# A change to a kernel

A Trainium2 kernel in raw Bass. Each change is traced through the code before it is run; then its result is given, and at the end why.

## The inputs

From the reference program:

~~~python
D_MODEL = 2048
BATCH = 1
SEQ = 256
DEPTH = 1
ATTN_WIDTH = D_MODEL // 2
ATTN_HEAD_DIM = 128
N_ATTN_HEADS = ATTN_WIDTH // ATTN_HEAD_DIM
SSM_WIDTH = D_MODEL - ATTN_WIDTH
SSM_HEAD_DIM = 64
N_SSM_HEADS = SSM_WIDTH // SSM_HEAD_DIM
N_SSM_GROUPS = 2
SSM_HEADS_PER_GROUP = N_SSM_HEADS // N_SSM_GROUPS
D_STATE = 128
SSM_CONV = 4
SSM_CHUNK = 256
SSM_CONV_CH = SSM_WIDTH + 2 * N_SSM_GROUPS * D_STATE
MOBA_BLOCK = 256
MOBA_TOPK = 3
MOBA_Q_CHUNK = 32
REL_BUCKETS = 32
REL_MAX_DIST = 128
FFN_DIM = 5632
FFN_CONV = 3
IN_COLS = 3 * ATTN_WIDTH + 2 * SSM_WIDTH + 2 * N_SSM_GROUPS * D_STATE + N_SSM_HEADS
EPS = 1e-6
D_MIX = D_MODEL
D_RWKV = D_MIX // 2
RWKV_HEAD = 64
RWKV_HEADS = D_RWKV // RWKV_HEAD
D_POOL = D_MIX - D_RWKV
POOL_WINDOWS = (2, 4, 8, 16)
N_POOL_GROUPS = len(POOL_WINDOWS)
POOL_GROUP = D_POOL // N_POOL_GROUPS
DECAY_LORA = max(32, int(round(1.8 * D_RWKV ** 0.5 / 32)) * 32)
AAA_LORA = max(32, int(round(1.8 * D_RWKV ** 0.5 / 32)) * 32)
def setup_inputs(seed=0):
    out = dict(first_inputs(seed))
    for name, value in second_inputs(seed + 1).items():
        if name != "x":
            out[name + "_2"] = value
    return out
def setup_inputs(seed=0):
    import zlib
    import numpy as np
    out = dict(_drawn_inputs(seed))
    spreads = {}
    factors = {'b_ada': 3.378,
     'norm_mix_g': 2.854,
     'attn_norm_g': 4.889,
     'conv_ssm_b': 8.0,
     'd_skip': 21.514,
     'ssm_norm_g': 4.38,
     'norm_ffn_g': 3.214,
     'conv_ffn_b': 8.0,
     'b_ada_2': 3.534,
     'w2_2': 2.808,
     'a0_2': 5.474,
     'ln_x_w_2': 5.15,
     'ln_x_b_2': 33.223,
     'pool_b_2': 21.428,
     'conv_b_2': 8.0,
     'pool_scale_2': 3.737,
     'norm2_g_2': 3.203}
    for name, (base, spread) in spreads.items():
        noise = np.random.default_rng([zlib.crc32(name.encode()), seed]).standard_normal(out[name].shape)
        drawn = base * np.exp(spread * noise) if base else spread * noise
        out[name] = jnp.asarray(drawn.astype(out[name].dtype))
    for name, factor in factors.items():
        out[name] = (out[name] * factor).astype(out[name].dtype)
    return out
~~~

## The kernel

This version passes the check below. Parts that the changes do not touch are left out, as marked.

~~~python
from contextlib import ExitStack
import numpy as np
import concourse.bass as bass
from concourse import mybir
F32 = mybir.dt.float32
F32R = mybir.dt.float32r
ALU = mybir.AluOpType
ACT = mybir.ActivationFunctionType
AX_X = mybir.AxisListType.X
P = 128
D = 2048
T = 256
KT = D // P
WIDTH = 1024
HT = WIDTH // P
# ... lines 16 to 32 left out
UNIT = 2048
# ... lines 34 to 56 left out
def slot_of(i, u0):
    return (u0 + i) % 4
# ... lines 59 to 87 left out
        return (i // (2 << m) == j // (2 << m)) & (i % (2 << m) >= (1 << m)) & (j % (2 << m) < (1 << m))
    def within(m):
        return np.where(i < CHUNK, m[:, :CHUNK], m[:, CHUNK:])
    put("low0", within(level(0)))
    put("up0", within(level(0).T))
    put("lev", np.concatenate([within(level(m)) for m in range(1, 6)], 1))
    put("strict_low", within(j < i))
    strict, incl = within(i < j), within(i <= j)
    put("mask3", np.concatenate([incl, strict, incl], 1))
    put("ident64", within(i == j))
    put("tri", i <= np.arange(T)[None, :])
    put("scan", np.broadcast_to(np.arange(T)[None, :] % CHUNK != 0, (P, T)))
    pos = np.arange(1, T + 1, dtype=np.float32)
    put("recip", np.broadcast_to(np.concatenate([1 / np.minimum(pos, w) for w in (2, 4, 8, 16)])[None], (P, 1024)))
    return c
def bucket_runs():
    d = np.arange(T)
    half = BUCKETS // 2
    large = half + (np.log(np.maximum(d, half).astype(np.float32) / half) / np.float32(np.log(MAX_DIST / half))
                    * half).astype(np.int32)
    b = np.where(d < half, d, np.minimum(large, BUCKETS - 1))
    return [(k, int(d[b == k][0]), int(d[b == k][-1])) for k in range(BUCKETS) if (b == k).any()]
class Steps:
    def __init__(self, eng, sem):
        self.eng, self.sem, self.off, self.k = eng, sem, 0, 0
    def add(self, ins):
        ins.then_inc(self.sem, 1)
        self.k += 1
    def settle(self):
        self.eng.wait_ge(self.sem, self.off + self.k)
    def link(self, ins):
        self.add(ins)
        self.settle()
def build_program(nc, a, out):
    with ExitStack() as ctx:
        def sem(name):
            return ctx.enter_context(nc.semaphore(name))
        def sb(stack, name, shape, dt=F32):
            return stack.enter_context(nc.sbuf_tensor(name, shape, dt))
# ... lines 127 to 133 stand in the diff
            rk_a = sb(under, "rk_a", [P, 4, T])
            y_raw = sb(under, "y_raw", [P, 4, T])
# ... lines 136 to 141 stand in the diff
        gain = sb(ctx, "gain", [P, KT])
        half_shift = sb(ctx, "half_shift", [P, 1])
        ident = sb(ctx, "ident", [P, P])
        ones = sb(ctx, "ones", [P, P])
# ... lines 146 to 152 stand in the diff
            first_raw = sb(s, "first_raw", [P, 4, D])
        with ExitStack() as s:
            hid_hi = sb(s, "hid_hi", [P, 2 * FFN_A, T], F32R)
# ... lines 156 to 162 stand in the diff
                logit_b = sb(under, "logit_b", [P, 4, 384])
                prob_t_b = sb(under, "prob_t_b", [P, 4, 384])
            xbc = sb(s, "xbc", [P, 12, T])
            z_ssm = sb(s, "z_ssm", [P, HT, T])
            qk = sb(s, "qk", [P, 16, T])
            v_tok = sb(s, "v_tok", [P, 2, WIDTH])
            tri = sb(s, "tri", [P, T])
            bias_row = sb(s, "bias_row", [HEADS, 384])
            relb = sb(s, "relb", [HEADS, BUCKETS])
# ... lines 172 to 178 stand in the diff
            with ExitStack() as t:
                dtcs = sb(t, "dtcs", [SSM_HEADS, 2, T])
# ... lines 181 to 187 stand in the diff
            rkv_b = sb(s, "rkv_b", [P, 6, T])
            v_a = sb(s, "v_a", [P, 2, T])
            wa_in = sb(s, "wa_in", [P, T])
            g_in = sb(s, "g_in", [P, 2, T])
            mu1 = sb(s, "mu1", [P, 27])
            ka1 = sb(s, "ka1", [P, HT])
            lora_g = sb(s, "lora_g", [P, 2, 2, P])
            wcon = sb(s, "wcon", [P, CCOL["tri"] - CCOL["head64"]])
            tmp_b = sb(s, "tmp_b", [P, 4, T])
            with ExitStack() as t:
                pool_w = sb(t, "pool_w", [P, 2, 4, T])
                pool_t2 = sb(t, "pool_t2", [P, HT, T])
                pool_t = sb(t, "pool_t", [P, HT, T])
                recip = sb(t, "recip", [P, 4, T])
                u_pool = sb(t, "u_pool", [P, HT, T])
            with ExitStack() as t:
                wk = [sb(t, f"wk{i}", [P, 6, T]) for i in range(2)]
                ar = [sb(t, f"ar{i}", [P, 2, T]) for i in range(2)]
                mats = [sb(t, f"mats{i}", [P, 4, 3, CHUNK]) for i in range(2)]
                n_low = [sb(t, f"n_low{i}", [P, 4, CHUNK]) for i in range(2)]
                inv = [sb(t, f"inv{i}", [P, 4, CHUNK]) for i in range(2)]
                inv_t = [sb(t, f"inv_t{i}", [P, 4, CHUNK]) for i in range(2)]
# ... lines 210 to 216 stand in the diff
        wtmp = [tmp, tmp_b]
        x_kept = nc.dram_tensor("x_kept", [P, KT, T], F32, kind="Internal")
        scratch = nc.dram_tensor("bias_rows", [HEADS, 384], F32, kind="Internal")
        w_loaded = [sem(f"w_loaded{i}") for i in range(4)]
        ada_loaded = [sem(f"ada_loaded{i}") for i in range(2)]
        par_in, c_in, c2_in, x_in, relb_in = sem("par_in"), sem("c_in"), sem("c2_in"), sem("x_in"), sem("relb_in")
        hi_ready, lo_ready = sem("hi_ready"), sem("lo_ready")
        units_used = sem("units_used")
        act_evac, dve_evac = sem("act_evac"), sem("dve_evac")
        ada_done, c_ready = sem("ada_done"), sem("c_ready")
        first_loaded = [sem(f"first_loaded{i}") for i in range(4)]
        dve_step = sem("dve_step")
        sq_ready, sq_used, var_ready, root_ready, rstd_ready = (
            sem("sq_ready"), sem("sq_used"), sem("var_ready"), sem("root_ready"), sem("rstd_ready"))
        n_t, n_hi, n_lo = sem("n_t"), sem("n_hi"), sem("n_lo")
        x_ready = sem("x_normed")
        hid_tap, hid_silu, hid_prod, hid_hi_s, hid_lo_s = (
            sem("hid_tap"), sem("hid_silu"), sem("hid_prod"), sem("hid_hi_ready"), sem("hid_lo_ready"))
        down_evac = sem("down_evac")
        stored = sem("stored")
        con_in, wkv_con_in, pool_in = sem("con_in"), sem("wkv_con_in"), sem("pool_in")
        bias_built, bias_out, bias_in = sem("bias_built"), sem("bias_out"), [sem(f"bias_in{b}") for b in range(2)]
        lora_wa_in, lora_g_in, x_out = sem("lora_wa_in"), sem("lora_g_in"), sem("x_out")
        x_back = [sem(f"x_back{i}") for i in range(3)]
        def pcol(name, j=0, n=1, rows=P):
            return par[0:rows, PCOL[name] + j:PCOL[name] + j + n]
        def at(t3, j):
            return t3[:, bass.ds(j, 1), :].rearrange("p a t -> p (a t)")
        def col(t2, j):
            return t2[:, bass.ds(j, 1)]
        def pc(name, j):
            return par[:, bass.ds(PCOL[name] + j, 1)]
        made = {}
        def S(name):
            if name not in made:
                made[name] = sem(name)
            return made[name]
        STATS = [16, 4, 4, 8, 16, 16, 16, 16, 16]
        sq_base = [sum(STATS[:i]) for i in range(len(STATS) + 1)]
        N_H1, N_SSM, N_ATT, N_F1, N_H2, N_POOL, N_RWKV, N_F2 = 0, 16, 24, 32, 48, 64, 72, 80
        def first_pair(q):
            return (SHIFT_M, SCALE_M)[q % 2] + q // 2
        def ada_after(pairs, i):
# ... lines 260 to 274 left out
        block = ctx.enter_context(nc.Block())
        @block.sync
        def _(sp):
            def load_w(u, slot, first=False):
                if not first:
                    sp.wait_ge(units_used, u - 1)
                src = a["w_stream"][bass.ds(u, 1)].rearrange("a p n -> p (a n)")
                sp.dma_start(w_raw[:, slot], src).then_inc(w_loaded[slot], 16)
# ... lines 283 to 366 left out
        def ssm_head(pe, mm, h):
# ... lines 368 to 372 left out
            mm(ps[rows, 1 + j % 2, 0:T], x_tok[:, 0, xs], lm[:, h % 4, 0:T], start=True, stop=False)
            mm(ps[rows, 1 + j % 2, P:T], x_tok[:, 1, xs], lm[:, h % 4, T:384], start=False,
# ... lines 375 to 397 left out
        def wkv_pe(pe, mm, pair, i):
# ... lines 399 to 416 left out
            for s, g, b in both:
                pe.wait_ge(S("kk_sq"), g + 1)
                mm(ps[:, b + 1, T:512], head64, wtmp[s][:, 3], start=True, stop=True).then_inc(S("kk_sum"), 1)
            pair(*units[2])
            pair(*units[3])
            for s, g, b in both:
                pe.wait_ge(S("rk"), g + 1)
                pe.wait_ge(S("v_tok"), g + 1)
                mm(ps[:, b + 2, 0:T], head64, wtmp[s][:, 3], start=True, stop=True).then_inc(S("rk_sum"), 1)
# ... lines 426 to 446 left out
            for m in range(5):
                for s, g, b in both:
                    NL = by_chunk(wtmp[s][:, 0])
# ... lines 450 to 477 left out
                for s, g, b in both:
                    YT = by_chunk(wtmp[s][:, 2])
# ... lines 480 to 490 left out
            for q in range(4):
                t, p = q // 2, slice(64 * (q % 2), 64 * (q % 2) + 64)
                tt = slice(64 * q, 64 * q + 64)
                for s, g, b in both:
                    if q == 0:
                        pe.wait_ge(S("inverted"), g + 1)
                        pe.wait_ge(S("mv"), g + 1)
# ... lines 498 to 526 left out
                for k, src, n in ((0, u_tok[s], 0), (1, tok[s][:, 2], 2)):
                    for t in range(2):
                        for h, p in enumerate(HALVES):
                            for e, rows in enumerate(HALVES):
                                last = mm(ps[rows, b + h, T + t * 64:T + t * 64 + 64], src[p, t, rows],
                                          mats[s][p, 2 * e + t, n, :], start=k == 0 and t == 0, stop=k == 1 and t == 1,
                                          skip_group_check=True)
                last.then_inc(S("y_mm"), 1)
            for s, g, b in both:
                pe.wait_ge(S("y"), g + 1)
                mm(ps[:, b + 1, 0:T], head64, wk[s][:, 0], start=True, stop=True).then_inc(S("y_sum"), 1)
            pe.wait_ge(lora_g_in, 16 * i + 16)
            for s, g, b in both:
                mm(ps[:, b + 2, 0:T], lora_g[:, s, 0, :], g_in[:, 0], start=True, stop=False)
                mm(ps[:, b + 2, 0:T], lora_g[0:32, s, 1, :], g_in[0:32, 1], start=False,
                   stop=True).then_inc(S("g_mm"), 1)
            for s, g, b in both:
                pe.wait_ge(S("y_sq"), g + 1)
                mm(ps[:, b + 1, T:512], head64, wtmp[s][:, 0], start=True, stop=True).then_inc(S("y_sq_sum"), 1)
            for u in units[6:]:
                pair(*u)
        @block.tensor
        def _(pe):
            mm = nc.tensor.matmul
            pe.nop().then_inc(units_used, 2)
            def stat(s, tiles=None, b=0):
                if s:
                    pe.wait_ge(var_ready, s)
                for k in tiles or range(STATS[s]):
                    q = sq_base[s] + k
                    pe.wait_ge(sq_ready, q + 1)
                    mm(bank(b), ones[:], tmp[:, q % 4], start=k == 0, stop=k == STATS[s] - 1).then_inc(sq_used, 1)
            def three(o, hi, lo, r_hi, r_lo, first, last, **kw):
                mm(o, hi, r_hi, start=first, stop=False, **kw)
                mm(o, hi, r_lo, start=False, stop=False, **kw)
                return mm(o, lo, r_hi, start=False, stop=last, **kw)
            def chunk(u0, e0, n0, kind, n_all=UNITS, i0=0):
                def body(c, par_):
                    pe.wait_ge(act_evac, c + (e0 + 1))
                    pe.wait_ge(dve_evac, c + (e0 + 1))
# ... lines 567 to 573 stand in the diff
                                last = three(bank(4 * par_ + i), w_h[:, w], w_l[:, w], h_hi[:, k], h_lo[:, k],
                                             k == 0, k == KT - 1)
                        elif kind == "cols":
                            for kk in range(4):
                                k = 4 * i + kk
                                for j in range(4):
                                    w = slice(kk * 512 + j * P, kk * 512 + j * P + P)
                                    last = three(bank(4 * par_ + j), w_h[:, w], w_l[:, w], h_hi[:, k],
                                                 h_lo[:, k], k == 0, k == KT - 1)
                        else:
                            for kk in range(4):
                                k = 4 * i + kk
                                w = slice(kk * 512, kk * 512 + 512)
                                for j in range(2):
                                    o, t = ps[:, 4 * par_ + j, :], slice(j * P, j * P + P)
                                    mm(o, h_hi[:, k, t], w_h[:, w], start=k == 0, stop=False)
                                    mm(o, h_lo[:, k, t], w_h[:, w], start=False, stop=False)
                                    last = mm(o, h_hi[:, k, t], w_l[:, w], start=False, stop=k == KT - 1)
                        last.then_inc(units_used, 1)
                return body
            def down(u0, hc0, e_next, n):
                pe.wait_ge(act_evac, e_next + 2)
                pe.wait_ge(dve_evac, e_next + 2)
                def body(b, first=False):
# ... lines 598 to 604 stand in the diff
                            last = three(o, w_h[:, w], w_l[:, w], at(hid_hi, 4 * b + i),
                                         at(hid_lo, 4 * b + i), first and i == 0 and j % 2 == 0, False,
                                         skip_group_check=True)
                        last.then_inc(units_used, 1)
                body(0, True)
                with pe.Fori(1, n // 4) as b:
                    body(b)
            def opens(n):
                pe.wait_ge(act_evac, n + 1)
                pe.wait_ge(dve_evac, n + 1)
            def pair(u, n, k0, first, n0=None, ks=(0, 8)):
# ... lines 616 to 622 stand in the diff
                    for j in range(2):
                        w = slice(k * 256 + j * P, k * 256 + j * P + P)
                        last = three(ps[:, n % 2, j * T:j * T + T], w_h[:, w], w_l[:, w], h_hi[:, k0 + k], h_lo[:, k0 + k],
                                     first and k == 0 and j == 0, False, skip_group_check=True)
                if ks[1] == 8:
                    last.then_inc(units_used, 1)
# ... lines 629 to 635 stand in the diff
                        pe.wait_ge(n_lo, N_H2 + k + 1)
                    w = slice(k * P, k * P + P)
                    last = three(o, w_h[:, w], w_l[:, w], h_hi[:, k], h_lo[:, k], k == 0, k == KT - 1)
                last.then_inc(units_used, 1)
            pe.wait_ge(con_in, 16)
            stat(0)
# ... lines 642 to 648 stand in the diff
                                 k == 0 and j % 2 == 0, False, skip_group_check=True)
                last.then_inc(units_used, 1)
            chunk(U_IN1, IN1, N_H1, "tile", i0=FIRST_IN1)(0, 0)
            chunk_runs(pe, 1, 6, IN1, chunk(U_IN1, IN1, N_H1, "cols"))
            chunk_runs(pe, 6, 8, IN1, chunk(U_IN1, IN1, N_H1, "tok"))
            pe.wait_ge(act_evac, OUT1 + 2)
            pe.wait_ge(dve_evac, OUT1 + 2)
            pe.wait_ge(S("decays"), 1)
            pe.wait_ge(con_in, 48)
            for j in range(4):
                last = nc.tensor.transpose(ps[:, 0, 16 * j:16 * j + 16], dtcs[:, j // 2, (j % 2) * P:(j % 2) * P + P],
                                           ident[0:16, 0:16])
            last.then_inc(S("dt_turned"), 1)
            pe.wait_ge(S("xbc_silu"), 3)
            for g in range(2):
                mm(ps[:, 1 + g, 0:256], xbc[:, 8 + g, 0:P], xbc[:, 10 + g, :], start=True, stop=True)
                last = mm(ps[:, 1 + g, 256:384], xbc[:, 8 + g, P:T], xbc[:, 10 + g, P:T], start=True, stop=True)
            last.then_inc(S("cb"), 1)
            for t in range(2):
                for j in range(8):
                    last = nc.tensor.transpose(ps[:, 3 + 2 * t + j // 4, (j % 4) * P:(j % 4) * P + P],
                                               xbc[:, j, t * P:t * P + P], ident[:])
            last.then_inc(S("x_turned"), 1)
            pe.wait_ge(S("x_tok"), 1)
            for h in range(SSM_HEADS):
                if h == 0:
                    pe.wait_ge(S("dt_tok"), 1)
                if h >= 4:
                    pe.wait_ge(S("decay_diff"), h - 3)
                mm(ps[:, 3 + h % 4, 0:T], ident[0:16, h:h + 1].to_broadcast([16, P]), dtcs[:, 1, :],
                   start=True, stop=True).then_inc(S("cs_rows"), 1)
                if h >= 3:
                    ssm_head(pe, mm, h - 3)
            for h in range(SSM_HEADS - 3, SSM_HEADS):
                ssm_head(pe, mm, h)
            stat(1)
            stat(2)
            pe.wait_ge(n_lo, N_ATT)
            for b in range(2):
# ... lines 688 to 698 left out
            for b in range(2):
                pe.wait_ge(S("prob_t"), b + 1)
                for i in range(4):
                    h = 4 * b + i
                    mm(ps[:, h, 0:T], v_tok[:, 0, h * P:h * P + P], prob_t[b][:, i, 0:T], start=True, stop=False)
                    last = mm(ps[:, h, P:T], v_tok[:, 1, h * P:h * P + P], prob_t[b][:, i, T:384], start=False, stop=True)
# ... lines 705 to 758 left out
        def wkv_act(act, A, hi_unit, evac, i):
# ... lines 760 to 771 left out
            for s, g, b in both:
                act.wait_ge(S("kk"), g + 1)
                A(wtmp[s][:, 3], wk[s][:, 3], ACT.Square).then_inc(S("kk_sq"), 1)
            act.wait_ge(dve_evac, rkv_chunk(i, 2)[0] + 3)
            if i == 3:
                act.nop().then_inc(act_evac, 16)
            for s, g, b in both:
                nc.scalar.copy(ar[s][:, 0], rkv_tile(i, 2, s)).then_inc(S("vc"), 1)
            hi_unit(units[2])
            for s, g, b in both:
                act.wait_ge(S("v_turned"), g + 1)
                nc.scalar.copy(tok[s][:, 2], ps[:, b + 2, T:512].rearrange("p (b t) -> p b t", b=2)).then_inc(S("v_tok"), 1)
            hi_unit(units[3])
            if i < 3:
                evac(i + 1, 0)
            for s, g, b in both:
                act.wait_ge(S("kk_floor"), g + 1)
                A(wtmp[s][:, 3], wtmp[s][:, 3], ACT.Ln, scale=float(2 ** LN_SHIFT)).then_inc(S("kk_ln"), 1)
            for s, g, b in both:
                act.wait_ge(S("kk_ln"), g + 1)
                A(wtmp[s][:, 3], wtmp[s][:, 3], ACT.Exp, scale=-0.5, bias=half_shift[:, 0:1]).then_inc(S("kk_rsqrt"), 1)
            for s, g, b in both:
                act.wait_ge(S("cs"), g + 1)
                A(wtmp[s][:, 1], wk[s][:, 1], ACT.Exp, scale=-EXPM05)
                A(wtmp[s][:, 2], wk[s][:, 1], ACT.Exp, scale=EXPM05)
                A(wtmp[s][:, 0], wtmp[s][:, 0], ACT.Exp, scale=-EXPM05).then_inc(S("decay_exps"), 1)
            for u in units[4:6]:
                hi_unit(u)
            if i < 3:
                evac(i + 1, 1)
            for m in range(5):
                for s, g, b in both:
                    act.wait_ge(S("half"), of(i, 5, m, s))
                    nc.scalar.copy(wtmp[s][:, 2], ps[:, b + 2, 0:T]).then_inc(S("yt"), 1)
                if m == 0:
                    for s, g, b in both:
                        act.wait_ge(S("tok_turned"), g + 1)
                        nc.scalar.copy(tok[s][:, 0:2], ps[:, b, :].rearrange("p (a b t) -> p a b t", a=2,
                                                                             b=2)).then_inc(S("tok"), 1)
                if m == 3:
                    hi_unit(after)
                if m == 2:
                    for s, g, b in both:
                        act.wait_ge(S("mv_mm"), g + 1)
                        nc.scalar.copy(mv[s][:].rearrange("p a b v -> p (a b v)"), ps[:, b, 0:T]).then_inc(S("mv"), 1)
            for q in range(4):
                p = slice(64 * (q % 2), 64 * (q % 2) + 64)
                for s, g, b in both:
                    act.wait_ge(S("u_mm"), of(i, 4, q, s))
                    nc.scalar.copy(u_tok[s][p, q // 2, :], ps[p, b, P:T]).then_inc(S("u"), 1)
            if i == 2:
                act.wait_ge(n_t, N_RWKV + 4)
                act.wait_ge(units_used, U_OUT2 + 2)
                nc.scalar.copy(h_hi[:, HT:KT], pool_raw[:]).then_inc(n_hi, 8)
            for s, g, b in both:
                act.wait_ge(S("y_mm"), g + 1)
                nc.scalar.copy(wk[s][:, 0], ps[:, b + 2, 0:T]).then_inc(S("y_states"), 1)
            for s, g, b in both:
                act.wait_ge(S("y_centred"), g + 1)
                A(wtmp[s][:, 0], wk[s][:, 0], ACT.Square).then_inc(S("y_sq"), 1)
            if i == 2:
                nc.scalar.copy(h_hi[:, 0:4], y_raw[:]).then_inc(n_hi, 4)
            for s, g, b in both:
                act.wait_ge(S("y_var"), g + 1)
                A(wtmp[s][:, 1], wtmp[s][:, 1], ACT.Ln).then_inc(S("y_ln"), 1)
            for s, g, b in both:
                act.wait_ge(S("y_ln"), g + 1)
                A(wtmp[s][:, 1], wtmp[s][:, 1], ACT.Exp, scale=-0.5).then_inc(S("y_rsqrt"), 1)
            if i >= 2:
                for s, g, b in both:
                    act.wait_ge(n_t, N_RWKV + g + 1)
                    nc.scalar.copy(h_hi[:, g], wtmp[s][:, 2]).then_inc(n_hi, 1)
        @block.scalar
        def _(act):
            A = nc.scalar.activation
            act.nop().then_inc(act_evac, 2)
            def hi(c, i, u0):
                if absent(c, i, u0):
# ... lines 850 to 861 stand in the diff
                act.wait_ge(n_lo, dst_free)
                for k, src in enumerate(tiles):
                    if down_done is not None and k % 4 == 0:
                        act.wait_ge(down_evac, down_done + k // 4 + 1)
                    q = sq_base[s] + k
                    if q >= 4:
                        act.wait_ge(sq_used, q - 3)
                    A(tmp[:, q % 4], src, ACT.Square).then_inc(sq_ready, 1)
            def root(s):
                act.wait_ge(var_ready, s + 1)
                A(rstd[:, s % 2], rstd[:, s % 2], ACT.Sqrt).then_inc(root_ready, 1)
            def norm(n0, dst, shifts):
                for k in range(len(shifts)):
                    act.wait_ge(n_t, n0 + k + 1)
                    A(h_hi[:, dst + k], tmp[:, (n0 + k) % 4], ACT.Identity, bias=shifts[k]).then_inc(n_hi, 1)
            def stream(u0, e0, c0, c1, evac, u_next):
                hi(c0, 2, u0)
                hi(c0, 3, u0)
                def body(c, par_):
                    hi(c, 0, u0)
                    hi(c, 1, u0)
                    evac[0](c - 1, 1 - par_)
                    hi(c, 2, u0)
                    evac[1](c - 1, 1 - par_)
                    hi(c, 3, u0)
                    evac[2](c - 1, 1 - par_)
                chunk_runs(act, c0 + 1, c1, e0, body)
                hi(0, 0, u_next)
                for f in evac:
                    f(c1 - 1, (e0 + c1 - 1) % 2)
                hi(0, 1, u_next)
            def none(c, par_):
                pass
            xs = [x[:, k] for k in range(KT)]
            zero = [pcol("zero")] * KT
            act.wait_ge(c_in, 16)
            A(ada_c[:], ada_c[:], ACT.Silu).then_inc(c_ready, 1)
            act.wait_ge(x_in, 16)
            stat(0, xs, 0)
# ... lines 901 to 908 left out
            act.wait_ge(units_used, U_QK + KT + 2)
            for e in range(2):
                nc.scalar.copy(qk[:, 8 * e:8 * e + 4].rearrange("p (b a) t -> p b (a t)", b=2),
                               ps[:, 4 * e:4 * e + 2, :]).then_inc(act_evac, 1)
            def in1_evac(c, par_):
                chunk_done(c, U_IN1)
                if c == 0:
                    act.wait_ge(units_used, U_IN1 + 7)
# ... lines 917 to 926 left out
                else:
                    o = 512 * (c - 6)
                    nc.scalar.copy(v_tok[:, 0, o:o + 512], ps[:, 4 * par_, :]).then_inc(act_evac, 1)
# ... lines 930 to 960 left out
            for b in range(2):
                act.wait_ge(S("probs_turned"), b + 1)
                nc.scalar.copy(prob_t[b][:], ps[:, 4 * b:4 * b + 4, 0:384]).then_inc(S("prob_t"), 1)
            for b in range(2):
                act.wait_ge(S("pv"), b + 1)
                nc.scalar.copy(qk[:, 4 * b:4 * b + 4], ps[:, 4 * b:4 * b + 4, 0:T]).then_inc(S("att_out"), 1)
# ... lines 967 to 974 left out
            def hidden(e0, u0, hc0, par_name):
# ... lines 976 to 985 left out
                def upper(c, par_):
                    act.wait_ge(hid_prod, c + (hc0 + 1))
                    nc.scalar.copy(hid_hi[:, bass.ds(2 * c, 2)], prod[:]).then_inc(hid_hi_s, 1)
# ... lines 989 to 1035 left out
            def lora_evac(tiles, c):
                act.wait_ge(units_used, U_LORA + tiles[-1] + 3)
# ... lines 1038 to 1041 left out
            def pool_evac(j):
                g, c = 3 - j, C_POOL + j
                act.wait_ge(units_used, U_POOL + 2 * j + 4)
                nc.scalar.copy(u_pool[:, 2 * g:2 * g + 2].rearrange("p a t -> p (a t)"), ps[:, c % 2, :]).then_inc(act_evac, 1)
            def rkv_evac(i, n):
                c, u = rkv_chunk(i, n)
                act.wait_ge(units_used, u + 4)
# ... lines 1049 to 1093 left out
        def wkv_dve(dve, steps, lo_unit, evac, add_half, i):
# ... lines 1095 to 1117 left out
            for s, g, b in both:
                tt(wtmp[s][:, 0], CS[s], LW[s], ALU.subtract).then_inc(S("cs"), 1)
# ... lines 1120 to 1122 left out
            for s, g, b in both:
                dve.wait_ge(S("kk_sum"), g + 1)
                ts(wtmp[s][:, 3], ps[:, b + 1, T:512], L2_FLOOR, None, ALU.max).then_inc(S("kk_floor"), 1)
# ... lines 1126 to 1132 left out
            for s, g, b in both:
                dve.wait_ge(S("kk_rsqrt"), g + 1)
                steps.add(tt(KK[s], KK[s], wtmp[s][:, 3], ALU.mult))
            steps.settle()
            for s, g, b in both:
                stt(out=wtmp[s][:, 3], in0=rkv_tile(i, 0, s), scalar=pcol("r_k", g), in1=KP[s], op0=ALU.mult,
# ... lines 1139 to 1143 left out
            for s, g, b in both:
                dve.wait_ge(S("decay_exps"), g + 1)
                dve.wait_ge(S("v_turned"), g + 1)
                stt(out=ar[s][:, 0], in0=KK[s], scalar=-1.0, in1=wtmp[s][:, 0], op0=ALU.mult, op1=ALU.mult)
                tt(ar[s][:, 1], rkv_tile(i, 0, s), wtmp[s][:, 1], ALU.mult)
                steps.add(V.tensor_copy(wc[s][:], wtmp[s][:, 1].rearrange("p (q t) -> p q t", t=CHUNK)[:, :, CHUNK - 1]))
                tt(BT[s], BT[s], wtmp[s][:, 2], ALU.mult)
                dve.wait_ge(S("rk"), g + 1)
                tt(KP[s], KP[s], wtmp[s][:, 2], ALU.mult).then_inc(S("tilded"), 1)
# ... lines 1153 to 1174 left out
            each(lambda s, g, b: tt(by_chunk(wtmp[s][:, 0]), n_low[s][:], all4(wk_const("lev")), ALU.mult))
# ... lines 1176 to 1183 left out
            for m in range(5):
                for s, g, b in both:
                    dve.wait_ge(S("doubled"), of(i, 5, m, s))
                    last = tt(inv_t[s][:], inv_t[s][:], by_chunk(ps[:, b + 1, 0:T]), ALU.add)
                    if m < 4:
                        steps.add(last)
                        steps.settle()
                        tt(by_chunk(wtmp[s][:, 0]), n_low[s][:], all4(wk_const("lev", j=m + 1)), ALU.mult).then_inc(S("n_lev"), 1)
# ... lines 1192 to 1199 left out
            for q in range(4):
                p = slice(64 * (q % 2), 64 * (q % 2) + 64)
                for s, g, b in both:
                    if q == 0:
                        dve.wait_ge(S("mv"), g + 1)
                    dve.wait_ge(S("rhs_mm"), of(i, 4, q, s))
                    tt(rhs[s][p], ps[p, b:b + 2, 0:64], mv[s][p, q // 2], ALU.add).then_inc(S("rhs"), 1)
# ... lines 1207 to 1221 left out
            for s, g, b in both:
                dve.wait_ge(S("y_sum"), g + 1)
                stt(out=LW[s], in0=ps[:, b + 1, 0:T], scalar=-1.0 / 64, in1=LW[s], op0=ALU.mult,
                    op1=ALU.add).then_inc(S("y_centred"), 1)
            if i == 2:
                dve.wait_ge(n_hi, N_POOL + 8)
                tt(h_lo[:, HT:KT], pool_raw[:], h_hi[:, HT:KT].bitcast(F32), ALU.subtract).then_inc(n_lo, 8)
            for s, g, b in both:
                dve.wait_ge(S("y_sq_sum"), g + 1)
                ts(wtmp[s][:, 1], ps[:, b + 1, T:512], 1.0 / 64, GN_EPS, ALU.mult, ALU.add).then_inc(S("y_var"), 1)
            if i == 2:
                dve.wait_ge(n_hi, N_RWKV + 4)
                tt(h_lo[:, 0:4], y_raw[:], h_hi[:, 0:4].bitcast(F32), ALU.subtract).then_inc(n_lo, 4)
            for s, g, b in both:
                dve.wait_ge(S("y_rsqrt"), g + 1)
                steps.add(stt(out=wtmp[s][:, 2], in0=LW[s], scalar=pcol("ln_w", g), in1=wtmp[s][:, 1], op0=ALU.mult,
                              op1=ALU.mult))
            steps.settle()
            each(lambda s, g, b: stt(out=wtmp[s][:, 2], in0=wtmp[s][:, 2], scalar=pcol("ln_b", g), in1=BON[s],
                                     op0=ALU.add, op1=ALU.add))
            for s, g, b in both:
                dve.wait_ge(S("g_mm"), g + 1)
                dst = y_raw[:, g] if i < 2 else wtmp[s][:, 2]
                tt(dst, wtmp[s][:, 2], ps[:, b + 2, 0:T], ALU.mult).then_inc(n_t, 1)
            for s, g, b in both:
                dve.wait_ge(n_t, N_RWKV + g + 1)
                if i >= 2:
                    dve.wait_ge(n_hi, N_RWKV + g + 1)
                    tt(h_lo[:, g], wtmp[s][:, 2], h_hi[:, g].bitcast(F32), ALU.subtract).then_inc(n_lo, 1)
                    dve.wait_ge(n_lo, N_RWKV + g + 1)
                dve.nop().then_inc(S("wk_free"), 1)
        @block.vector
        def _(dve):
            V = nc.vector
            stt, ts, tt = V.scalar_tensor_tensor, V.tensor_scalar, V.tensor_tensor
            steps = Steps(dve, dve_step)
            dve.nop().then_inc(dve_evac, 2)
            def lo(c, i, u0):
                if absent(c, i, u0):
# ... lines 1261 to 1270 stand in the diff
                dve.wait_ge(ada_loaded[slot], 8 * pair - 8 * slot - 8 * (ADA_FIRST - 2))
                ada_sum(pair, ada_raw[:, slot])
            def ada_sum(pair, rows):
                stt(out=rows, in0=rows, scalar=1.0, in1=ada_c[:], op0=ALU.mult, op1=ALU.mult,
                    accum_out=col(mod, pair)).then_inc(ada_done, 1)
            def first_ada(q):
                dve.wait_ge(first_loaded[q % 4], 16 * (q // 4 + 1))
                ada_sum(first_pair(q), first_raw[:, q % 4])
            def mod_bias(m0, n):
                dve.wait_ge(ada_done, m0 + n)
                steps.link(tt(mod[:, m0:m0 + n], mod[:, m0:m0 + n], pcol("b_ada", m0, n), ALU.add))
            def var(s, width, b=0):
                dve.wait_ge(sq_used, sq_base[s + 1])
                ts(rstd[:, s % 2], bank(b), 1.0 / width, EPS, ALU.mult, ALU.add).then_inc(var_ready, 1)
            def inverse(s):
                dve.wait_ge(root_ready, s + 1)
                V.reciprocal(rstd[:, s % 2], rstd[:, s % 2]).then_inc(rstd_ready, 1)
                dve.wait_ge(rstd_ready, s + 1)
            def norm(n0, s, src, gains, shifts, dst):
                for k0 in range(0, len(src), 4):
                    dve.wait_ge(n_lo, n0 + k0)
                    for k in range(k0, k0 + 4):
                        stt(out=tmp[:, (n0 + k) % 4], in0=src[k], scalar=gains[k], in1=rstd[:, s % 2], op0=ALU.mult,
                            op1=ALU.mult).then_inc(n_t, 1)
                    for k in range(k0, k0 + 4):
                        dve.wait_ge(n_hi, n0 + k + 1)
                        stt(out=h_lo[:, dst + k], in0=tmp[:, (n0 + k) % 4], scalar=shifts[k],
                            in1=h_hi[:, dst + k].bitcast(F32), op0=ALU.add, op1=ALU.subtract).then_inc(n_lo, 1)
            def gains_of(scale0, name):
                mod_bias(scale0 - KT, 2 * KT)
                steps.link(stt(out=gain[:], in0=mod[:, scale0:scale0 + KT], scalar=1.0, in1=pcol(name, 0, KT),
                               op0=ALU.add, op1=ALU.mult))
                return [gain[:, k:k + 1] for k in range(KT)]
            def finish(c, e0, evac, u_next):
                lo(0, 0, u_next)
                for f in evac:
                    f(c, (e0 + c) % 2)
                lo(0, 1, u_next)
            def stream(u0, e0, c0, c1, evac, p0, pairs, u_next=None):
# ... lines 1310 to 1349 left out
            for k in range(KT):
# ... lines 1351 to 1365 left out
                stt(out=h_lo[:, k], in0=tmp[:, k % 4], scalar=mod[:, m], in1=h_hi[:, k].bitcast(F32), op0=ALU.add,
                    op1=ALU.subtract).then_inc(n_lo, 1)
            lo(0, FIRST_IN1, U_IN1)
            dve.wait_ge(units_used, U_QK + KT + 2)
# ... lines 1370 to 1426 left out
            for c in range(8):
                for i in range(4):
# ... lines 1429 to 1432 left out
                    if c == 1 and i == 2:
                        dve.wait_ge(units_used, U_IN1 + 7)
# ... lines 1435 to 1450 left out
            for t in range(2):
                for f in range(2):
                    last = tt(x_tok[:, t, 512 * f:512 * f + 512].rearrange("p (h v) -> p h v", h=8),
                              ps[:, 3 + 2 * t + f, :].rearrange("p (h v) -> p h v", h=8),
                              dt_tok[:, t, 8 * f:8 * f + 8].unsqueeze(2).to_broadcast([P, 8, 64]), ALU.mult)
            last.then_inc(S("x_tok"), 1)
            def decay_diff(h):
# ... lines 1458 to 1460 left out
                for t in range(2):
                    last = ts(lm[:, h % 4, 256 * t:256 + 128 * t], ps[:, 3 + h % 4, 128 * t:T],
                              dt_tok[:, 2 + t, h:h + 1], 0.0, ALU.subtract, ALU.min)
# ... lines 1464 to 1495 left out
            for b in range(2):
# ... lines 1497 to 1507 left out
                for q, (o, n) in enumerate(((0, T), (T, P))):
                    last = tt(logit[b][:, :, o:o + n], logit[b][:, :, o:o + n],
                              att_m[b][:, 4 * q:4 * q + 4].unsqueeze(2).to_broadcast([P, 4, n]), ALU.subtract)
# ... lines 1511 to 1522 left out
            var(3, WIDTH)
# ... lines 1524 to 1533 left out
            def hidden(e0, hc0, par_name):
# ... lines 1535 to 1546 left out
                def product(c, par_):
                    dve.wait_ge(hid_silu, c + (hc0 + 1))
                    tt(prod[:], silu_g[:], conv_y[:, par_, 2:4], ALU.mult).then_inc(hid_prod, 1)
                def rest(c, par_):
                    dve.wait_ge(hid_hi_s, c + (hc0 + 1))
                    tt(hid_lo[:, bass.ds(2 * c, 2)], prod[:], hid_hi[:, bass.ds(2 * c, 2)].bitcast(F32),
                       ALU.subtract).then_inc(hid_lo_s, 1)
                return (taps, product, rest)
            def down(u0, n, gate0, p0, pairs, e_next, done, u_next=None):
# ... lines 1556 to 1572 left out
                dve.wait_ge(units_used, u0 + n + 2)
# ... lines 1574 to 1635 left out
            def pool_group(j):
# ... lines 1637 to 1647 left out
                tt(u_pool[:, k], dst[:, k], u_pool[:, k], ALU.subtract).then_inc(S("pool_means"), 1)
# ... lines 1649 to 1656 left out
            def add_half(j):
                dve.wait_ge(units_used, U_OUT2 + j + 3)
# ... lines 1659 to 1729 left out
        def _(pool):
# ... lines 1731 to 1741 left out
            def load_ada(pair, slot):
                pool.wait_ge(ada_done, pair - 1)
                src = a["ada_stream"][bass.ds(pair, 1)].rearrange("a p n -> p (a n)")
                G.dma_start(ada_raw[:, slot], src).then_inc(ada_loaded[slot], 16)
# ... lines 1746 to 1756 left out
def _units(w):
    k, n = w.shape
    return w.reshape(k // 512, 4, P, n // 512, 512).transpose(3, 0, 2, 1, 4).reshape(-1, P, UNIT)
def _pair_units(w):
    k, n = w.shape
    return w.reshape(k // 1024, 8, P, n // 256, 256).transpose(3, 0, 2, 1, 4).reshape(-1, P, UNIT)
def _tile_units(w):
    full = np.zeros((D, 512), w.dtype)
    full[:, :w.shape[1]] = w
    return full.reshape(KT, P, 4, P).transpose(2, 1, 0, 3).reshape(4, P, UNIT)
# ... lines 1767 to 1770 left out
def lay_out(i):
# ... lines 1772 to 1778 left out
    stream = ([w_in[:, :2048].reshape(KT, P, D), _tile_units(w_in[:, 5632:])[:4 - FIRST_IN1], _units(w_in[:, 3072:4096]),
# ... lines 1780 to 1784 left out
              + [_pair_units(i["w_out_2"][0][WIDTH:]), _pair_units(i["w_out_2"][0][:WIDTH])]
# ... lines 1786 to 1812 left out
    lora_wa = np.concatenate([i["w2_2"][0], i["a2_2"][0]]).reshape(P, HT, P).transpose(1, 0, 2)
    lora_g = np.zeros((2 * P, WIDTH), np.float32)
# ... lines 1815 to 1837 left out
~~~

## The check

Each version is built for the chip and then run in the instruction-level simulator with its race detector on. The run must end, and the outputs must be finite and agree with the reference within bounds. A version can fail by a data race, a semaphore race, a deadlock, NaN or inf, wrong values, a read of memory that it has not written, or a refusal by the build. The simulator fills memory that was never written with NaN and refuses most reads of bytes that still belong to an earlier tile.

## Change 1, to the kernel above

~~~diff
--- before.py
+++ after.py
@@ -127,7 +127,7 @@
         with ExitStack() as under:
             w_lo = sb(under, "w_lo", [P, 4, UNIT], F32R)
         w_raw = sb(ctx, "w_raw", [P, 4, UNIT])
-        w_hi = sb(ctx, "w_hi", [P, 2, UNIT], F32R)
+        w_hi = sb(ctx, "w_hi", [P, 4, UNIT], F32R)
         ada_raw = sb(ctx, "ada_raw", [P, 2, D])
         ada_c = sb(ctx, "ada_c", [P, D])
         with ExitStack() as under:
@@ -136,6 +136,10 @@
             pool_raw = sb(under, "pool_raw", [P, HT, T])
         x = sb(ctx, "x", [P, KT, T])
         h_hi = sb(ctx, "h_hi", [P, KT, T], F32R)
+        with ExitStack() as under:
+            x_tok = sb(under, "x_tok", [P, 2, WIDTH])
+        with ExitStack() as under:
+            prob_t_a = sb(under, "prob_t", [P, 4, 384])
         h_lo = sb(ctx, "h_lo", [P, KT, T], F32R)
         par = sb(ctx, "par", [P, NPAR])
         mod = sb(ctx, "mod", [P, 2 * MODS])
@@ -146,7 +150,11 @@
         with ExitStack() as under:
             scan_m = sb(under, "scan_m", [P, T])
             lora_wa = sb(under, "lora_wa", [P, 2, P])
+        with ExitStack() as under:
+            mv = [sb(under, f"mv{i}", [P, 2, 2, 64]) for i in range(2)]
         rstd = sb(ctx, "rstd", [P, 2, T])
+        with ExitStack() as under:
+            prod = sb(under, "prod", [P, 2, T])
         tmp = sb(ctx, "tmp", [P, 4, T])
         ps = ctx.enter_context(nc.psum_tensor("ps", [P, 8, 512], F32))
         with ExitStack() as s:
@@ -156,7 +164,6 @@
             hid_lo = sb(s, "hid_lo", [P, 2 * FFN_A, T], F32R)
             conv_y = sb(s, "conv_y", [P, 2, 4, T])
             silu_g = sb(s, "silu_g", [P, 2, T])
-            prod = sb(s, "prod", [P, 2, T])
         with ExitStack() as s:
             with ExitStack() as under:
                 bias_b = sb(under, "bias_b", [P, 4, T])
@@ -172,7 +179,7 @@
             with ExitStack() as t:
                 bias = [sb(t, "bias", [P, 4, T]), bias_b]
                 logit = [sb(t, "logit", [P, 4, 384]), logit_b]
-                prob_t = [sb(t, "prob_t", [P, 4, 384]), prob_t_b]
+                prob_t = [prob_t_a, prob_t_b]
                 att_m = [sb(t, f"att_m{b}", [P, 8]) for b in range(2)]
                 att_s = [sb(t, f"att_s{b}", [P, 8]) for b in range(2)]
                 att_r = [sb(t, f"att_r{b}", [P, 8]) for b in range(2)]
@@ -181,7 +188,6 @@
                 dt_tok = sb(t, "dt_tok", [P, 4, SSM_HEADS])
                 with ExitStack() as v:
                     sp_w = sb(v, "sp_w", [SSM_HEADS, 5, T])
-                x_tok = sb(t, "x_tok", [P, 2, WIDTH])
                 cb_t = sb(t, "cb_t", [P, 2, 384])
                 lm = sb(t, "lm", [P, 4, 384])
         with ExitStack() as s:
@@ -210,7 +216,6 @@
                 tok = [sb(t, f"tok{i}", [P, 3, 2, P]) for i in range(2)]
                 u_tok = [sb(t, f"u_tok{i}", [P, 2, P]) for i in range(2)]
                 wc = [sb(t, f"wc{i}", [P, 4]) for i in range(2)]
-                mv = [sb(t, f"mv{i}", [P, 2, 2, 64]) for i in range(2)]
                 rhs = [sb(t, f"rhs{i}", [P, 2, 64]) for i in range(2)]
                 state = [sb(t, f"state{i}", [P, 64]) for i in range(2)]
                 state_w = [sb(t, f"state_w{i}", [P, 64]) for i in range(2)]
@@ -567,7 +572,7 @@
                     for i in range(i0, 4):
                         pe.wait_ge(lo_ready, 4 * c + (u0 + i + 1))
                         pe.wait_ge(n_lo, min(n0 + (16 if kind == "tile" else 4 * i + 4), n_all))
-                        w_h, w_l = w_hi[:, slot_of(i, u0) % 2], w_lo[:, slot_of(i, u0)]
+                        w_h, w_l = w_hi[:, slot_of(i, u0)], w_lo[:, slot_of(i, u0)]
                         if kind == "tile":
                             for k in range(KT):
                                 w = slice(k * P, k * P + P)
@@ -598,7 +603,7 @@
                     for i in range(4):
                         pe.wait_ge(hid_lo_s, 2 * b + (hc0 + i // 2 + 1))
                         pe.wait_ge(lo_ready, 4 * b + (u0 + i + 1))
-                        w_h, w_l = w_hi[:, slot_of(i, u0) % 2], w_lo[:, slot_of(i, u0)]
+                        w_h, w_l = w_hi[:, slot_of(i, u0)], w_lo[:, slot_of(i, u0)]
                         for j in range(16):
                             w = slice(j * P, j * P + P)
                             o = ps[:, j // 2, (j % 2) * T:(j % 2) * T + T]
@@ -616,7 +621,7 @@
                 if first and ks[0] == 0:
                     opens(n)
                 pe.wait_ge(lo_ready, u + 1)
-                w_h, w_l = w_hi[:, u % 2], w_lo[:, u % 4]
+                w_h, w_l = w_hi[:, u % 4], w_lo[:, u % 4]
                 for k in range(*ks):
                     if n0 is not None:
                         pe.wait_ge(n_lo, n0 + k + 1)
@@ -629,7 +634,7 @@
             def lora_tile(i):
                 u = U_LORA + i
                 pe.wait_ge(lo_ready, u + 1)
-                w_h, w_l = w_hi[:, u % 2], w_lo[:, u % 4]
+                w_h, w_l = w_hi[:, u % 4], w_lo[:, u % 4]
                 o = ps[:, (C_LORA + i // 2) % 2, (i % 2) * T:(i % 2) * T + T]
                 for k in range(KT):
                     if i == 0:
@@ -642,7 +647,7 @@
             for k in range(KT):
                 pe.wait_ge(n_lo, N_H1 + k + 1)
                 pe.wait_ge(lo_ready, U_QK + k + 1)
-                w_h, w_l = w_hi[:, k % 2], w_lo[:, k % 4]
+                w_h, w_l = w_hi[:, k % 4], w_lo[:, k % 4]
                 for j in range(16):
                     w = slice(j * P, j * P + P)
                     last = three(ps[:, j // 2, (j % 2) * T:(j % 2) * T + T], w_h[:, w], w_l[:, w], h_hi[:, k], h_lo[:, k],
@@ -850,12 +855,13 @@
                     return
                 slot = slot_of(i, u0)
                 act.wait_ge(w_loaded[slot], 16 * c + 16 * ((u0 + i) // 4 + 1))
-                act.wait_ge(units_used, 4 * c + (u0 + i + 1))
-                nc.scalar.copy(w_hi[:, slot % 2], w_raw[:, slot]).then_inc(hi_ready, 1)
+                act.wait_ge(units_used, 4 * c + (u0 + i - 1))
+                nc.scalar.copy(w_hi[:, slot], w_raw[:, slot]).then_inc(hi_ready, 1)
             def hi_unit(u):
                 act.wait_ge(w_loaded[u % 4], 16 * (u // 4 + 1))
-                act.wait_ge(units_used, u + 1)
-                nc.scalar.copy(w_hi[:, u % 2], w_raw[:, u % 4]).then_inc(hi_ready, 1)
+                if u >= 4:
+                    act.wait_ge(units_used, u - 1)
+                nc.scalar.copy(w_hi[:, u % 4], w_raw[:, u % 4]).then_inc(hi_ready, 1)
             def chunk_done(c, u0):
                 act.wait_ge(units_used, 4 * c + (u0 + 4 + 2))
             def stat(s, tiles, dst_free, down_done=None):
@@ -1261,10 +1267,10 @@
                     return
                 slot = slot_of(i, u0)
                 dve.wait_ge(hi_ready, 4 * c + (u0 + i + 1))
-                tt(w_lo[:, slot], w_raw[:, slot], w_hi[:, slot % 2].bitcast(F32), ALU.subtract).then_inc(lo_ready, 1)
+                tt(w_lo[:, slot], w_raw[:, slot], w_hi[:, slot].bitcast(F32), ALU.subtract).then_inc(lo_ready, 1)
             def lo_unit(u):
                 dve.wait_ge(hi_ready, u + 1)
-                tt(w_lo[:, u % 4], w_raw[:, u % 4], w_hi[:, u % 2].bitcast(F32), ALU.subtract).then_inc(lo_ready, 1)
+                tt(w_lo[:, u % 4], w_raw[:, u % 4], w_hi[:, u % 4].bitcast(F32), ALU.subtract).then_inc(lo_ready, 1)
             def chunk_done(c, u0):
                 dve.wait_ge(units_used, 4 * c + (u0 + 4 + 2))
             def ada(pair, slot):
~~~

### Trace

1. The diff, in order.
 - `w_hi` grows from 2 to 4 slots, +16384 B per partition.
 - `x_tok` (8192 B) and `prob_t_a` (6144 B) each move into an `under` stack just before `h_lo`.
 - `mv` (two tensors of 1024 B) moves into an `under` stack before `rstd`; `prod` (2048 B) into one before `tmp`.
 - The old allocations of `prod`, `prob_t`, `x_tok` and `mv` go.
 - PE reads `w_hi` by `slot_of(i, u0)`, `u % 4` or `k % 4`.
 - ACT `hi` and `hi_unit` write four slots and wait two units less on `units_used`. DVE `lo` and `lo_unit` read the same slots.

2. Does the weaker `units_used` wait still free a `w_hi` slot? `pe.nop().then_inc(units_used, 2)` makes the value 2 plus the units finished. For u=10 the wait is 9, so 7 units (0 to 6) are finished. Slot 10%4=2 was last used by unit 6. For u=4 the wait is 3, so unit 0 is finished, and slot 0 is free. For u<4 nothing was there. In `hi`, 4c+u0+i-1 is the same u-1. `load_w` waits for u-1 too. The counts agree, and this closes.

3. Do all readers name the slot that ACT wrote? `slot_of(i, u0)` is (u0+i)%4 and the chunk stride is 4 units, so c does not change it. The first phase uses `k % 4` with unit U_QK+k; the passing code already used `w_lo[:, k % 4]` beside `lo_unit`'s u%4, so U_QK is 0 modulo 4. Both `lo` bodies, `chunk`, `down`, `pair` and `lora_tile` changed with it. The two DVE inputs and the output all start at partition 0. No reader of two slots is left in the printed lines.

4. Space. The top of SBUF gains 16384 B from `w_hi`. The overlays cost nothing where the following tensor is at least as large: `h_lo` 16384 B over 8192 and 6144; `rstd` 2048 over 2048; `tmp` 4096 over 2048. The scopes lose 2048 B (FFN), 6144 B (attention), 8192 B (SSM) and 2048 B (WKV). NPAR and several constants are left out, so no total can be formed.

5. `x_tok` lies on `h_lo` tiles 0 to 7. Is an `h_lo` read still open at its write? DVE writes `x_tok` after the PE transposes that signal `x_turned`, and these follow the last "tok" chunk on PE. The Trainium skill's TensorE page states that matmuls complete in program order, so the `h_lo` reads are over. The last readers are the `ssm_head` matmuls, ahead of `stat(1)`, whose result the SSM norm needs through `sq_used`. That norm writes `h_lo` only after them.

6. `prob_t_a` lies on `h_lo` tiles 0 to 5. It is written by ACT after `probs_turned` and read by PE before `S("pv")`. Would the SSM norm's output be hit? The weights multiply 8 attention and 8 SSM tiles. The SSM destination call is left out; a destination of 8 to 15 would be clear of both overlays. Attention's own norm needs `att_out`, which follows `pv`. Nothing printed contradicts this.

7. `prod` lies on `tmp` slots 0 and 1. `product` waits `hid_silu`, which depends on a PE chunk that waited on `n_lo` for the norm, hence after the last `tmp` reads. At the end, `rest` reads `prod` and signals `hid_lo_s`, PE `down` waits on it, and the next `stat` waits `down_evac` before squaring into `tmp`. Closed for the printed lines.

8. `mv` lies on `rstd`. Does anything else lie there? The code just above is `with ExitStack() as under: scan_m = ...; lora_wa = ...`. That stack closes, and then the new `with ExitStack() as under: mv = [...]` opens at the same base. `scan_m` [P, 256] takes bytes 0 to 1023 and `lora_wa` [P, 2, 128] bytes 1024 to 2047. `mv0` [P, 2, 2, 64] takes 0 to 1023 and `mv1` 1024 to 2047. So `mv0` is `scan_m` and `mv1` is `lora_wa`, byte for byte, and `rstd` shares both.

9. Is that overlap in time? `mv` is written in every round i=0..3 by `nc.scalar.copy(mv[s][:]...)` at m=2, after `mv_mm` only. `rhs` reads it in q=0..3. `scan_m` is the mask of ones broken each 64 tokens, and the cumulative sum behind `tt(wtmp[s][:, 0], CS[s], LW[s], ALU.subtract)` is formed again each round. `lora_wa` holds 2 of the 8 head tiles (`lora_wa` is laid out as P, HT, P), so it is reloaded for each round by a DMA that counts `lora_wa_in`.

10. Round 0: `lora_wa` holds the tiles for i=0, PE uses them early, and the DMA for i=1 may then bring the next two into bytes 1024 to 2047. ACT writes `mv1` into these bytes at m=2 and DVE reads them until q=3. The copy's own wait is only on `mv_mm`, and the diff adds no wait to the DMA side. The gate on PE having read the old weights does not by itself order a prefetch against the copy into `mv1` or the `rhs` reads. The loading line and its gate are left out. If the gate were the end of the round, `lora_wa` would survive and only `scan_m` would fail.

11. `scan_m` in round 1: after round 0, its bytes hold `mv0`. The diff adds no reload, so the scan for i=1 reads another tensor's bytes or gives wrong sums. That access is ordered behind the ACT write by `S("mv")`, so it is no race in itself. With a single load, this fault is certain, one round later.

12. `rstd` against `mv`: the `H2` norm finishes with `rstd` before the WKV chunks, and the next `var` comes after the last `rhs` on DVE. This pair closes.

13. Weighing: the four-slot ring holds. The `mv` placement collides with two tensors live through WKV. The first meeting is in round 0, the `lora_wa` load for the next round against the ACT write and DVE reads of `mv1`. The overwritten `scan_m` follows in round 1. A data race is the likeliest first report, with foreign data or wrong values next.

Verdict before the run: it fails with a data race (chance of passing: 6 in 100).

### Result

The version read memory that it had not written, or went out of bounds.

~~~text
RuntimeError: Attempt to read data for sbuf tensor lora_wa (id: 26) accessed memory that's potentially conflicting with
  - mv1 (line 126, 
~~~

## Trying a fix

Steps 8 to 10 found this fault: `lora_wa` in the message shares bytes 1024 to 2047 with `mv1`, and `scan_m` has the same slip under `mv0`. The message is cut after `line 126`. `mv` needs bytes idle from `mv_mm` to the last `rhs`; `wtmp[s][:, 1]` offers 1024.

~~~diff
--- before.py
+++ after.py
@@ -151,6 +151,4 @@
             scan_m = sb(under, "scan_m", [P, T])
             lora_wa = sb(under, "lora_wa", [P, 2, P])
-        with ExitStack() as under:
-            mv = [sb(under, f"mv{i}", [P, 2, 2, 64]) for i in range(2)]
         rstd = sb(ctx, "rstd", [P, 2, T])
         with ExitStack() as under:
@@ -221,4 +219,5 @@
                 state_w = [sb(t, f"state_w{i}", [P, 64]) for i in range(2)]
         wtmp = [tmp, tmp_b]
+        mv = [w[:, 1].rearrange("p (a b v) -> p a b v", a=2, b=2) for w in wtmp]
         x_kept = nc.dram_tensor("x_kept", [P, KT, T], F32, kind="Internal")
         scratch = nc.dram_tensor("bias_rows", [HEADS, 384], F32, kind="Internal")
~~~

DVE last reads the exponentials in `wtmp[s][:, 1]` before `tilded`, which the matmul behind `mv_mm` likely follows. Its next write is the `y_var` one, after the last `rhs` read on the same engine. No bytes are added, and `scan_m` and `lora_wa` keep theirs. The risks are a left-out use of that tile during the doubling, indexing of a rearranged view, and a fault hidden in the later phases. The printed uses make passing likely. Chance of passing: 85 in 100.

The patched version passed the check.

The run confirms that `mv` can live in `wtmp[s][:, 1]` and that no second fault shows; the patched version was not run on a chip. The patch cures the overlap of `scan_m` and `lora_wa` alike, adds no wait, and keeps the four slots of `w_hi`. It gives up only the place of `mv` on `rstd`. That the doubling leaves this tile alone, and that `mv_mm` follows `tilded`, rested partly on left-out lines.

## Why change 1 failed

The deciding rule is that a read of bytes owned by another tensor is in most cases refused; it comes from the stated check. A stack that closes hands its base to the next one, so both tenants of `rstd` must hold nothing still to be read when another is written there.

Before the change, `mv` stood in the WKV stack beside `wc` and `rhs`, on bytes of its own, and that kept the masks and weights whole.

On a chip nothing refuses the read. If the weights are loaded before the copy and read after it, the matmul takes `mv1`'s numbers instead. That is argued from the code, not run.

The trace in hindsight. Steps 8 to 11 reached the right buffers, and step 10 had the right pair. Step 13 went wrong with "A data race is the likeliest first report". It let a pair taken as unordered, which step 10 had made depend on a gate that is left out, outrank a read of overwritten bytes.

Step 11 had already said that the scan for i=1 "reads another tensor's bytes", and that this access is ordered behind the ACT write. By the stated check the simulator refuses such a read, so step 11's own finding, for a mask loaded once, pointed to a refused read. Step 13 also passed over that the same ownership test meets `lora_wa` if its load is ordered before the copy into `mv1` and the copy before the read.

Step 10's case in which `lora_wa` survives does not fit the message. No run shows a race between the load and `mv1`, and none shows the `scan_m` fault by itself. The patched version is free of it, since `mv` no longer lies there. The slot counts of steps 2 and 3 hold.

To carry over. When a tensor is laid under others in a reopened stack, check it against every neighbour that shares its bytes, over all rounds of the loop. If a value written before the overwrite is read after it, in the same round or a later one, without being written again, and the overwrite is ordered after the value's write and earlier reads and before the later read, forecast a refused read of another tensor's bytes before a race.
